# A change to a kernel

A Trainium2 kernel in Tile. Each change is traced through the code before it is run; then its result is given, and at the end why.

## The inputs

From the reference program:

~~~python
D_MODEL = 1024
BATCH = 1
SEQ = 512
DEPTH = 1
HEAD_DIM_A = 64
WIDTH_A = D_MODEL // 2
N_HEADS_A = WIDTH_A // HEAD_DIM_A
HEAD_DIM_B = 64
WIDTH_B = D_MODEL // 2
N_HEADS_B = WIDTH_B // HEAD_DIM_B
CONV_K = 5
CHUNK = 64
N_DIR = 2
N_GROUPS = 4
EXPERTS_PER_GROUP = 8
N_EXPERTS = N_GROUPS * EXPERTS_PER_GROUP
TOP_K = 2
D_EXPERT = D_MODEL // 4
N_MOD = 6
EPS = 1e-6
NEG_INF = -1e30
SPLIT_WIDTHS = (3 * WIDTH_A, WIDTH_A, 2 * N_DIR * N_HEADS_A,
                2 * WIDTH_B, WIDTH_B, WIDTH_B, 2 * N_DIR * N_HEADS_B, 2 * D_MODEL)
D_IN = sum(SPLIT_WIDTHS)
SPLIT_POINTS = tuple(sum(SPLIT_WIDTHS[: i + 1]) for i in range(len(SPLIT_WIDTHS) - 1))
DEPTH_2 = 2
MLA_HEADS = 4
QK_NOPE_DIM = 128
QK_ROPE_DIM = 64
QK_HEAD_DIM = QK_NOPE_DIM + QK_ROPE_DIM
V_HEAD_DIM = 128
Q_LORA_RANK = 256
KV_LORA_RANK = 128
ROPE_THETA = 10000.0
SB_HEADS = 4
SB_HEAD_DIM = 128
D_FF = 2816
CONV_WIDTH = 3
BLOCK_Q = 128
SUB = 16
N_SUB = BLOCK_Q // SUB
MLA_WIDTH = MLA_HEADS * V_HEAD_DIM
def setup_inputs(seed=0):
    out = dict(first_inputs(seed))
    for name, value in second_inputs(seed + 1).items():
        if name != "x":
            out[name + "_2"] = value
    return out
def setup_inputs(seed=0):
    import zlib
    import numpy as np
    out = dict(_drawn_inputs(seed))
    spreads = {}
    factors = {'ada_b': 5.421,
     'norm_mix_g': 8.0,
     'norm_ffn_g': 5.012,
     'gdn_norm_g': 8.0,
     'mlstm_i_bias': 31.403,
     'mlstm_f_bias': 2.734,
     'mlstm_norm_g': 8.0,
     'final_norm_g': 2.78,
     'g_norm1_2': 8.0,
     'b_in_2': 7.641,
     'g_q_lat_2': 8.0,
     'g_kv_lat_2': 8.0,
     'g_q_head_2': 8.0,
     'g_k_head_2': 8.0,
     'g_norm2_2': 6.512,
     'b_conv_2': 7.055}
    for name, (base, spread) in spreads.items():
        noise = np.random.default_rng([zlib.crc32(name.encode()), seed]).standard_normal(out[name].shape)
        drawn = base * np.exp(spread * noise) if base else spread * noise
        out[name] = __import__('jax').numpy.asarray(drawn.astype(out[name].dtype))
    for name, factor in factors.items():
        out[name] = (out[name] * factor).astype(out[name].dtype)
    return out
~~~

## The kernel

This version passes the check below. Parts that the changes do not touch are left out, as marked.

~~~python
import contextlib
import numpy as np
import concourse.bacc as bacc
import concourse.bass as bass
import concourse.tile as tile
from concourse import mybir
from concourse.bass_utils import run_bass_kernel_spmd
F32 = mybir.dt.float32
F32R = mybir.dt.float32r
BF16 = mybir.dt.bfloat16
I32 = mybir.dt.int32
U32 = mybir.dt.uint32
# ... lines 13 to 17 left out
P = 128
T = 512
D = 1024
KD = 8
EPS = 1e-6
NEG = -1.0e30
NMAIN, NEXT = 16, 16
NSLOT = NMAIN + NEXT
# ... lines 26 to 31 left out
def _consts():
    p = np.arange(P)
    same = (p[:, None] // 64) == (p[None, :] // 64)
    parts = [("ident", np.eye(P))]
    parts.append(("nrev", np.where(p[:, None] > p[None, :], -1.0, 0.0)))
# ... lines 37 to 41 left out
    parts.append(("rot", rot))
# ... lines 43 to 45 left out
    parts.append(("sel", sel.reshape(P, 64)))
    parts.append(("row32", np.broadcast_to((p % 32 == 0)[:, None], (P, P))))
    parts.append(("latn", np.where(p < 32, 1 / 256, 1 / 128)[:, None]))
    parts.append(("causal", np.where(p[None, :] <= p[:, None], 0.0, NEG)))
    inv = 1.0 / (np.float32(10000.0) ** (np.arange(32, dtype=np.float32) * np.float32(2.0 / 64)))
    parts.append(("freq", inv.astype(np.float32)[p % 32][:, None]))
# ... lines 52 to 56 left out
    parts += [
# ... lines 58 to 67 left out
    parts += [
# ... lines 69 to 76 left out
    for name, a in parts:
# ... lines 78 to 145 left out
class Build:
# ... lines 147 to 163 left out
    def mm(self, out, lhsT, rhs, start=True, stop=True):
        return self.nc.tensor.matmul(out, lhsT, rhs, start=start, stop=stop)
# ... lines 166 to 176 left out
    def dma(self, q, out, in_):
        return getattr(self.nc, q).dma_start(out, in_)
# ... lines 179 to 200 left out
    def setup(self, ctx):
        tc, nc = self.tc, self.nc
        self.gp = ctx.enter_context(tc.tile_pool(name="gp", bufs=1))
        self.ps = ctx.enter_context(tc.tile_pool(name="ps", bufs=1, space=PSUM))
        self.dp = ctx.enter_context(tc.tile_pool(name="dp", bufs=1, space=DRAM))
# ... lines 206 to 226 left out
    def pd(self, name="pd"):
        return self.ps.tile([P, T], F32, tag="d", bufs=self.ps_d, name=name)
    def pc(self, name="pc"):
        return self.ps.tile([P, T], F32, tag="c", bufs=self.ps_c, name=name)
# ... lines 231 to 270 left out
    def unit(self, key, sel):
# ... lines 272 to 281 left out
        return (i,) + self.ready.pop(i)
# ... lines 283 to 296 left out
    def _ahead(self, i):
        self._loads()
        while self.nsplit < len(self.order_in) and sum(s[0] != "raw" for _, s in self.order_in[i + 1:self.nsplit + 1]) <= self.w_ahead:
# ... lines 300 to 308 left out
            elif self.last[k] == j:
# ... lines 310 to 337 left out
    def fmu(self, key, sel, act, bank=None):
        ps = self.lead_ps.pop((key, sel), None)
        if ps is None:
            u = self.unit(key, sel)
            ps = (bank or self.pd)()
# ... lines 343 to 355 left out
    def lead_g(self, units, act, last=0):
        us = [self.unit(*u) for u in units]
        yield
        ps = [self.pd() for _ in us]
        nk = us[0][1].shape[1]
        def mm(i, k):
            self.mm3(ps[i], us[i][1][:, k, :], us[i][2][:, k, :], act[0][:, k, :], act[1][:, k, :], k == 0, k == nk - 1)
# ... lines 363 to 377 left out
    def ada(self, w, c, bias, out, groups, eng=None):
        for g in groups:
            ps = self.ps.tile([P, T], F32, tag="a", bufs=self.ps_a, name="pa")
            pend = None
            for j in range(9):
                if j < 8:
# ... lines 384 to 392 left out
                    else:
                        h = KD // 2
                        for k in range(h, KD):
                            self.act(t[:, k, :], t[:, k, :], AF.Copy, scale=c[:, k:k + 1])
# ... lines 397 to 411 left out
    def ada_first(self, w, c, bias, out, pool):
        r = pool.tile([P, KD, 32], F32, name="crep")
        self.nc.vector.tensor_copy(r, c.unsqueeze(2).to_broadcast([P, KD, 32]))
        pcol = self.ps.tile([P, T], F32, tag="a", bufs=self.ps_a, name="pa")
# ... lines 416 to 432 left out
    def rsqrt(self, v):
# ... lines 434 to 436 left out
        self.act(y, t, AF.Exp, scale=-0.5)
# ... lines 438 to 450 left out
    def stats_mm(self, ps, k, sq, w=None, n=KD - 1):
# ... lines 452 to 469 left out
        ps = self.pc("pn")
# ... lines 471 to 486 left out
        ps = self.pc(name)
# ... lines 488 to 490 left out
    def modulate(self, xs, rb, A, B, hi, lo, pool):
        nc = self.nc
        pend = None
        for k in range(KD + 1):
            if k < KD:
                t = pool.tile([P, T], F32, tag="md", bufs=4, name="md")
                self.tt(t, xs[k], rb, OP.mult)
                self.act(hi[:, k, :], t, AF.Identity, scale=A[:, k:k + 1], bias=B[:, k:k + 1])
# ... lines 499 to 502 left out
    def proj_norm(self, *args):
        with self.tc.tile_pool(name="pn", bufs=1, reuse_waits="tile") as pool:
            yield from self.proj_norm_in(pool, *args)
    def proj_norm_in(self, pool, units, act, x, gt, A, B, nxt):
# ... lines 507 to 511 left out
        st, pend = self.pc("pst"), None
# ... lines 513 to 519 left out
        pd = [self.pd() for _ in us]
        def mm(ps, u, a, c, ks):
            for k in ks:
                self.mm3(ps[:, c], u[1][:, k, :], u[2][:, k, :], a[0][:, k, c], a[1][:, k, c], k == 0, k == nk - 1)
        def resid(i, c):
            m = m0 + i
            self.stt(x[:, m, c], pd[i][:, c], gt[:, m:m + 1], x[:, m, c], OP.mult, OP.add)
# ... lines 527 to 552 left out
        def subs(n):
            while len(wait) > n:
                k, c, t = wait.pop(0)
                self.stt(lo[:, k, c], t, B[:, k:k + 1], hi[:, k, c].bitcast(F32), OP.add, OP.subtract)
        c, d = C
        for i in range(NL):
            mm(pd[i], us[i], act, c, range(nk))
# ... lines 560 to 567 left out
        for i in range(NL):
            mm(pd[i], us[i], act, d, range(nk))
# ... lines 570 to 574 left out
            elif i == 1:
# ... lines 576 to 583 left out
        pv = [self.pd() for _ in vs]
# ... lines 585 to 643 left out
    def tok_major(self, w, n0, evac, dim=KD):
# ... lines 645 to 647 left out
        for t in range(4):
            if t % 2 == 0:
                ps = self.pd(self.nm("tm"))
# ... lines 651 to 666 left out
    def conv5(self, ps, wname, nt, j, out):
        self.act(out, ps, AF.Copy, scale=self.vc(wname, 2 * nt + j))
# ... lines 669 to 672 left out
    def softplus(self, x, out, mx, tag):
# ... lines 674 to 677 left out
        self.act(e, c, AF.Exp, scale=-1.0)
# ... lines 679 to 692 left out
        ps = self.fm(*self.gate_unit, self.h)
# ... lines 694 to 780 left out
    def gdn_pre(self, qk, v, decay=None):
# ... lines 782 to 790 left out
        for j in range(4):
# ... lines 792 to 795 left out
            self.act(r, r, AF.Exp, scale=-0.5)
# ... lines 797 to 820 left out
    def gdn(self, g, mx, qk, v, Y, Tm, z_d, o_d, side=None, decay=None):
# ... lines 822 to 934 left out
        py = self.pc("pY")
# ... lines 936 to 941 left out
        for d in range(2):
            for par in range(2):
# ... lines 944 to 946 left out
                if par:
                    self.act(dst, src, AF.Copy, scale=-1.0)
# ... lines 949 to 1074 left out
        self.act(sq, of, AF.Square, scale=0.125)
# ... lines 1076 to 1090 left out
    def spill_fm(self, w, n0, nm, dram, conv=None, bias=None):
        for m in range(nm):
# ... lines 1093 to 1096 left out
            elif bias is not None:
                self.ts(st, ps, bias[:, m:m + 1], None, OP.add)
            elif m % 2:
# ... lines 1100 to 1114 left out
    def mlstm_gates(self, gp, mp):
# ... lines 1116 to 1169 left out
        for d in range(2):
            self.act(self.em[:, d], pev[:, d, :, 8 * d:8 * d + 8], AF.Exp, scale=-1.0)
# ... lines 1172 to 1184 left out
    def mlstm(self, mp, qk, v_d, o_d, oh, ol):
# ... lines 1186 to 1214 left out
        for i in range(len(steps) + 1):
# ... lines 1216 to 1229 left out
            if i > 0:
                f, a = steps[i - 1]
                r = rowt.pop(i - 1)
                if a == 0:
                    po = [[self.pc("pm") if hh == 0 else self.pd("pm") for _ in range(2)] for hh in range(2)]
# ... lines 1235 to 1240 left out
                if a == 3:
# ... lines 1242 to 1258 left out
                    out = self.mlstm_out(mp, f, hs, o_d, oh, ol)
# ... lines 1260 to 1267 left out
    def mlstm_out(self, mp, f, hs, o_d, oh, ol):
# ... lines 1269 to 1279 left out
        self.act(e, e, AF.Exp, scale=-1.0)
# ... lines 1281 to 1283 left out
        self.act(sq, hs, AF.Square, scale=0.125)
# ... lines 1285 to 1296 left out
        ps = self.pc("pht")
        for n in range(4):
            self.tr(ps[:, n * P:(n + 1) * P], hv[:, n], self.ident)
        self.act(oh[:, f, :], ps, AF.Copy)
        self.tt(ol[:, f, :], ps, oh[:, f, :].bitcast(F32), OP.subtract)
        yield 0.5
    def gate_loads(self, gate_d, c, pool, ahead=3):
        gt = {}
        def get(m):
# ... lines 1306 to 1309 left out
            self.act(gt[m], gt[m], AF.Tanh, scale=0.5)
# ... lines 1311 to 1319 left out
    def branch_a(self, w, act, ya, gate_d, pool, ahead=3):
        get = self.gate_loads(gate_d, 0, pool, ahead)
        for m in range(KD):
# ... lines 1323 to 1325 left out
            ps = self.pd()
# ... lines 1327 to 1330 left out
    def merge(self, w, act, ya, gate_d, dst, pool):
        get = self.gate_loads(gate_d, 1, pool)
        pend = None
        for m in range(KD):
# ... lines 1335 to 1337 left out
            ps = self.pd()
# ... lines 1339 to 1347 left out
    def merge_split(self, y, yh, yl):
        self.act(yh, y, AF.Copy, scale=0.5)
# ... lines 1350 to 1352 left out
        st, pend = self.pc("pst"), None
# ... lines 1354 to 1363 left out
    def route_start(self, xp, pool, xT, sh, sc, wrt):
# ... lines 1365 to 1381 left out
        self.plt = self.ps.tile([P, T], F32, tag="a", bufs=self.ps_a, name="plt")
# ... lines 1383 to 1388 left out
        def ready(k):
# ... lines 1390 to 1392 left out
            self.act(xa, xT[:, k, :], AF.Copy, scale=A[:, k:k + 1])
# ... lines 1394 to 1402 left out
            else:
                lt = pool.tile([36, T], F32, tag="xa", bufs=2, name="lt")
                self.act(lt, self.plt[0:36, :], AF.Copy)
                pl = self.pl = self.pd("plog")
# ... lines 1407 to 1412 left out
    def route(self, rp):
# ... lines 1414 to 1446 left out
        oh = t("oh", 2, 4, 32)
        for c, q in ((0, q1), (1, q2)):
            tt(oh[:, c].rearrange("p n (g e) -> p n g e", g=4), q.unsqueeze(2).to_broadcast([P, 4, 4, 8]), gb, OP.mult)
        tt(os[:, 0:4], oh[:, 0], oh[:, 1], OP.add)
# ... lines 1451 to 1480 left out
        tt(dots[0], oh, rk.unsqueeze(1).to_broadcast([P, 2, 4, 32]), OP.mult)
# ... lines 1482 to 1488 left out
        tt(dots[1], oh, row(L), OP.mult)
# ... lines 1490 to 1507 left out
        self.tab = self.mg.tile([P, 4, NSLOT], F32, name="tab")
# ... lines 1509 to 1513 left out
        ov, nx, st = t("ov", 32), self.mg.tile([P, 32], F32, name="nx"), self.mg.tile([P, 32], F32, name="nst")
# ... lines 1515 to 1526 left out
        tt(dots[0], oh, row(st), OP.mult)
        ts(fl, fl, 999.0, None, OP.add)
        red(cx, dots[0], axis=AX.X, op=OP.add)
        tt(cx, cx, fl, OP.add)
        self.ext_in = st, nx, cx, px
        nf = t("nf", NMAIN)
        ts(nf, cnt[:, 0:NMAIN], 64.0, None, OP.is_gt)
        self.stt(nf, cnt[:, NMAIN:2 * NMAIN], 64.0, nf, OP.is_gt, OP.max)
        self.need = self.mg.tile([P, NMAIN], I32, name="need")
        nc.vector.tensor_copy(self.need, nf)
    def table_rows(self, hc, hv):
        for c, eng in ((0, None), (1, self.nc.gpsimd)):
            s = slice(4 * c, 4 * c + 4)
            sh = [P, 4, 4, hc.shape[2]]
            self.tt(hv[:, s], hc[:, s].unsqueeze(2).to_broadcast(sh), self.vals[:, s].unsqueeze(3).to_broadcast(sh), OP.mult, eng=eng)
    def table(self, hp, hv, cols):
        pt = self.pc("ptab")
        n = 4 * hv.shape[3]
        for i in range(8):
            self.mm(pt[:, 0:n], hp[i // 4][:, i % 4], hv[:, i].rearrange("p a x -> p (a x)"), i == 0, i == 7)
        pv = pt[:, 0:n].rearrange("p (a x) -> p a x", a=4)
        self.ts(self.ids[:, cols], pv[:, 0, :], OOB, None, OP.add)
        self.nc.vector.tensor_copy(self.tab[:, :, cols], pv)
    def route_extra(self, scratch):
        nc = self.nc
        st, nx, cx, px = self.ext_in
        i128 = self.cc("iota128")
        hp = [a.rearrange("p (n x) -> p n x", n=4) for a in scratch[0:2]]
        for c in range(2):
            self.tt(hp[c], i128.unsqueeze(1).to_broadcast([P, 4, P]), px[:, c].unsqueeze(2).to_broadcast([P, 4, P]), OP.is_equal)
        hc = scratch[2][:, 0:8 * NEXT].rearrange("p (i x) -> p i x", i=8)
        hv = scratch[3][:, 0:32 * NEXT].rearrange("p (i a x) -> p i a x", i=8, a=4)
        self.tt(hc, i128[:, 0:NEXT].unsqueeze(1).to_broadcast([P, 8, NEXT]),
                cx.rearrange("p c n -> p (c n)").unsqueeze(2).to_broadcast([P, 8, NEXT]), OP.is_equal)
        self.table_rows(hc, hv)
        self.ext_in = st, nx, hp, hv, scratch
    def route_extra2(self):
        nc = self.nc
        st, nx, hp, hv, scratch = self.ext_in
        i128 = self.cc("iota128")
        self.table(hp, hv, slice(NMAIN, NSLOT))
        st, nx = [v[0:1, :].unsqueeze(1).to_broadcast([1, NEXT, 32]) for v in (st, nx)]
        col = i128[0:1, 0:NEXT].unsqueeze(2).to_broadcast([1, NEXT, 32])
        a, b = [v[0:1, 0:NEXT * 32].rearrange("p (x e) -> p x e", e=32) for v in scratch[0:2]]
        self.tt(a, st, col, OP.is_le)
        self.tt(b, st, nx, OP.add)
        self.tt(b, b, col, OP.is_gt)
        self.tt(a, a, b, OP.mult)
        self.tt(a, a, i128[0:1, 0:32].unsqueeze(1).to_broadcast([1, NEXT, 32]), OP.mult)
        ef = self.mg.tile([1, NEXT + 1], F32, name="xe")
        nc.vector.tensor_reduce(ef[:, 0:NEXT], a, axis=AX.X, op=OP.add)
        nc.vector.tensor_reduce(ef[:, NEXT:], self.ext_in[1][0:1, :], axis=AX.X, op=OP.add)
        self.ext = self.mg.tile([1, NEXT + 1], I32, name="moe_ext")
        nc.vector.tensor_copy(self.ext, ef)
    def gather(self, idx, i):
        x = self.xg[i % len(self.xg)]
        self.nc.gpsimd.indirect_dma_start(out=x, out_offset=None, in_=self.xa_d, in_offset=bass.IndirectOffsetOnAxis(ap=idx, axis=0),
                                          bounds_check=T - 1, oob_is_err=False)
        return x
    def moe_xt(self, mp, x):
        xt = mp.tile([P, KD, P], F32, tag="xt", bufs=2, name="xt")
        xv = x.rearrange("p (q k) -> p k q", k=KD)
        for b in range(2):
            ps = self.pc("pxt")
            for k in range(4):
                self.tr(ps[:, k * P:(k + 1) * P], xv[:, 4 * b + k, :], self.ident)
            self.tt(xt[:, 4 * b:4 * b + 4, :], ps.rearrange("p (k t) -> p k t", k=4),
                    self.b8[:, 4 * b:4 * b + 4].unsqueeze(2).to_broadcast([P, 4, P]), OP.add)
        return xt
    def moe_up(self, ps, xt, gu, k, parts):
        for i, r, n in parts:
            self.mm(ps[i][r:r + n, :], xt[:, k, r:r + n], gu[i][:, :, k, :], k == 0, k == KD - 1)
    def moe_act(self, s, ps, w, rows):
        self.act(s[rows], ps[rows, 0:256], AF.Silu)
        self.stt(s[rows], s[rows], w[rows], ps[rows, 256:512], OP.mult, OP.mult)
    def moe_st(self, mp, ss):
        n = len(ss)
        pt = self.pc("pst")
        for i, s in enumerate(ss):
            sv = s.rearrange("p (q k) -> p k q", k=2)
            for k in range(2):
                self.tr(pt[:, (2 * i + k) * P:(2 * i + k + 1) * P], sv[:, k, :], self.ident)
# ... lines 1609 to 1621 stand in the diff
                    part(k, narrow, False, False)
        part(1, wide, False, True)
        ys = []
        for py in pys:
            yh, yl = [mp.tile([P, T], F32R, tag="y", bufs=4, name=n) for n in ("yh", "yl")]
            self.act(yh, py, AF.Copy)
            self.tt(yl, py, yh.bitcast(F32), OP.subtract)
            ys.append((yh, yl))
        return ys
    def moe_hot(self, tok):
        oh = self.gp.tile([P, T], F32R, tag="sq", bufs=2, name="toh")
        self.ts(oh, self.tokens, tok, None, OP.is_equal)
        return oh
    def moe_back(self, y, oh, h, ks):
        for j in ks:
            k, s = 4 * h + j, slice(j * P, (j + 1) * P)
            ps = self.pc("pb")
            self.mm(ps, y[0][:, s], oh, True, False)
            self.mm(ps, y[1][:, s], oh, False, True)
            x = self.mx[:, k, :]
            self.stt(x, ps, self.mgt[:, k:k + 1], x, OP.mult, OP.add)
    def moe_ring(self, mw, wg, wu, wd, gu_bufs, dn_bufs):
        self.gus, self.dns = {}, {}
        def gu(e, _, eng):
            t = mw.tile([P, 2, KD, 256], F32, tag="gu", bufs=gu_bufs, name="gu")
            self.dma(eng, t[:, 0], wg[e].rearrange("(p k) f -> p k f", k=KD))
            self.dma(eng, t[:, 1], wu[e].rearrange("(p k) f -> p k f", k=KD))
            self.gus[e] = t
        def dn(e, h, eng):
            t = mw.tile([P, 2, T], F32, tag="dn", bufs=dn_bufs, name="dn")
            self.dma(eng, t, wd[e].rearrange("(p k) d -> p k d", k=2)[:, :, h * T:(h + 1) * T])
            self.dns[e, h] = t
        queue, n = [], [0, 0]
        for c in range(NMAIN + 1):
            for f, c_, h in ((gu, c, 0), (dn, c - 1, 0), (dn, c - 1, 1)):
                if 0 <= c_ < NMAIN:
                    for i in range(2):
                        queue.append((f, n[f is dn], c_ + 16 * i, h))
                        n[f is dn] += 1
        def pump(nu, nd, top=99, eng="sync"):
            while queue and top and queue[0][1] < (nd + dn_bufs if queue[0][0] is dn else nu + gu_bufs):
                f, _, e, h = queue.pop(0)
                f(e, h, eng)
                top -= 1
        return pump
    def moe_rows(self, mp):
        nc = self.nc
        self.xg = [mp.tile([P, D], F32, name=f"xg{i}") for i in range(3)]
        for x in self.xg:
            nc.gpsimd.memset(x, 0.0)
        self.sA = [self.gp.tile([P, 256], F32, tag="adacc", bufs=2, name=f"sa{i}") for i in range(2)]
        self.sB = [mp.tile([P, 256], F32, name=f"sb{i}") for i in range(2)]
        for i in range(2):
            nc.gpsimd.memset(self.sA[i][96:128] if i == 0 else self.sA[i][32:64], 0.0)
            nc.gpsimd.memset(self.sB[i][0:32] if i == 0 else self.sB[i][64:96], 0.0)
        self.zero = mp.tile([P, T], BF16, name="zero")
        nc.gpsimd.memset(self.zero, 0.0)
        self.tokens = mp.tile([P, T], F32, name="tokens")
        for i in range(4):
            self.ts(self.tokens[:, i * P:(i + 1) * P], self.cc("iota128"), i * P - OOB, None, OP.add, eng=nc.gpsimd)
    def moe(self, mp, pump, tab_d):
        tab, ids = self.tab, self.ids
        n = NMAIN
        rows = ((slice(0, 64), slice(64, 96)), (slice(32, 64), slice(64, 128))), ((slice(0, 32), slice(64, 128)), (slice(0, 64), slice(96, 128)))
        parts = ((((0, 0, 64), (1, 64, 64)), ((0, 64, 32), (1, 32, 32))), (((1, 0, 64), (0, 64, 64)), ((0, 0, 32), (1, 96, 32))))
        g, xt, ps, s, st, y, oh, need = {}, {}, {}, {}, {}, {}, {}, {}
# ... lines 1688 to 1744 stand in the diff
        ext = self.ext
        n = nc.values_load(ext[0:1, NEXT:NEXT + 1], min_val=0, max_val=NEXT)
        with tc.For_i(0, n, 1) as i:
            e = nc.sync.value_load(ext[0:1, bass.ds(i, 1)], min_val=0, max_val=31)
            gu = mw.tile([P, 2, KD, 256], F32, tag="gu", bufs=gu_bufs, name="gux")
            self.dma("sync", gu[:, 0], wg[bass.ds(e, 1)].rearrange("o (p k) f -> p (o k) f", k=KD))
            self.dma("sync", gu[:, 1], wu[bass.ds(e, 1)].rearrange("o (p k) f -> p (o k) f", k=KD))
            dn = [mw.tile([P, 2, T], F32, tag="dn", bufs=dn_bufs, name="dnx") for _ in range(2)]
            for h in range(2):
                self.dma("sync", dn[h], wd[bass.ds(e, 1)].rearrange("o (p k) d -> p (o k) d", k=2)[:, :, h * T:(h + 1) * T])
            tab = mp.tile([P, 4], F32, tag="tabx", bufs=1, name="tabx")
            self.dma("sync", tab, tab_d[:, :, bass.ds(i + NMAIN, 1)].rearrange("p c o -> p (c o)"))
            ids = mp.tile([P, 1], U32, tag="idsx", bufs=1, name="idsx")
            self.ts(ids, tab[:, 0:1], OOB, None, OP.add)
            w = mp.tile([P, 1], F32, tag="wx", bufs=1, name="wx")
            self.tt(w, tab[:, 1:2], tab[:, 2:3], OP.add)
            x = self.gather(ids, 0)
            self.act(x, x, AF.Copy, scale=tab[:, 3:4])
            xt = self.moe_xt(mp, x)
            ps = self.pd("pgx")
            for k in range(KD):
                self.moe_up([ps], xt, [gu], k, [(0, 0, P)])
            s = self.sA[0]
            self.moe_act(s, ps, w, slice(0, P))
            st = self.moe_st(mp, [s])
            ys = self.moe_down(mp, st, [[d] for d in dn], [(0, 0, P)])
            oh = self.moe_hot(tab[:, 0:1])
            for h in range(2):
                self.moe_back(ys[h], oh, h, range(4))
    def moe_block(self, xT, gt, wg, wu, wd, gu_bufs=6, dn_bufs=8):
        tc = self.tc
        self.mx, self.mgt = xT, gt
        tab_d = self.dp.tile([P, 4, NSLOT], F32, name="tab_d")
        with tc.tile_pool(name="mw", bufs=1, reuse_waits="tile") as mw, tc.tile_pool(name="mg", bufs=1, reuse_waits="tile") as mg:
            pump = self.moe_ring(mw, wg, wu, wd, gu_bufs, dn_bufs)
            pump(0, 0, 7)
            self.mg = mg
            self.moe_rows(mg)
            with tc.tile_pool(name="rp", bufs=1, reuse_waits="tile") as rp:
                self.route(rp)
            with tc.tile_pool(name="mp", bufs=1, reuse_waits="tile") as mp:
                self.moe(mp, pump, tab_d)
                self.moe_extra(mp, mw, wg, wu, wd, tab_d, gu_bufs, dn_bufs)
    def moe_end(self, xT, g, sc, sh):
        tc, nc = self.tc, self.nc
        gf = self.vc("g_fin")
        xs = [xT[:, k, :] for k in range(KD)]
        A = self.gain(g, sc)
        Ag = self.gp.tile([P, KD], F32, name="Ag")
        self.tt(Ag, A, gf, OP.mult)
        g2 = self.gp.tile([P, KD], F32, name="gfin2")
        self.tt(g2, gf, gf, OP.mult)
        w2 = self.gp.tile([P, 1], F32, name="gfin2d")
        self.ts(w2, g2[:, KD - 1:KD], 1.0 / D, None, OP.mult)
        with tc.tile_pool(name="md", bufs=1, reuse_waits="tile") as mc:
            s1, s2 = self.pc("pn"), self.pc("pn")
            sq = []
            for k in range(KD):
                q = mc.tile([P, T], F32, name=f"sqg{k}")
                if k % 2:
                    self.act(q, xs[k], AF.Square)
                else:
                    self.tt(q, xs[k], xs[k], OP.mult)
                sq.append(q)
            self.prime()
            for a, z in ((0, 4), (4, KD - 1)):
                for k in range(a, z):
                    self.stats_mm(s1, k, sq[k])
                for k in range(a, z):
                    self.stats_mm(s2, k, sq[k], g2[:, k:k + 1])
            p2 = self.pc("pn2")
            parts = [self.gp.tile([P, T], F32, tag="sq", bufs=2, name="part") for _ in range(2)]
            nc.vector.tensor_copy(parts[0], s1)
            self.act(parts[1], s2, AF.Copy)
            for i in range(2):
                self.stats_cols(p2, 8 * i, parts[i], sq[KD - 1], w2 if i else None)
            m = self.gp.tile([P, 2, 4], F32, name="m2")
            pv = p2[:, 0:16].rearrange("p (a i n) -> p i a n", a=2, i=2)
            nc.vector.tensor_copy(m, pv[:, 0])
            self.tt(m, m, pv[:, 1], OP.add)
# ... lines 1825 to 1871 left out
    def rms4(self, groups, scale):
        A = self.al
        n = 32 * len(groups)
        ps = self.pc("prr")
# ... lines 1876 to 1880 left out
        self.ts(v, ps[0:n], scale, EPS, OP.mult, OP.add)
        self.act(t, v, AF.Ln)
        self.act(y, t, AF.Exp, scale=-0.5)
# ... lines 1884 to 1891 left out
        ps = self.pc("pr4")
# ... lines 1893 to 1917 left out
    def mla(self, l, o):
# ... lines 1919 to 1924 left out
        with self.tc.tile_pool(name="al", bufs=1, reuse_waits="tile") as self.al:
            yield from self.mla_qkv(l, qn, qr, kn, kp, v)
        with self.tc.tile_pool(name="ae", bufs=1, reuse_waits="tile") as self.al:
# ... lines 1928 to 2018 left out
    def mla_attend(self, qn, qr, kn, kp, v, o):
# ... lines 2020 to 2022 left out
        for h in range(5):
            pp = []
            for n in range(4):
# ... lines 2026 to 2041 left out
                if pend is not None:
                    hp, es = pend
                    if n == 0:
                        po = self.pd("po")
# ... lines 2046 to 2062 left out
        ps = self.pc("prot")
# ... lines 2064 to 2068 left out
    def stick(self, q, k, v, o):
        nc, A = self.nc, self.ap
        pend = None
        for h in range(5):
            zs, ls = [], []
            acc = None
            if h < 4:
                for n in (3, 2, 1, 0):
# ... lines 2077 to 2082 left out
                    self.act(e[:, c:], e[:, c:], AF.Exp, scale=-1.0)
# ... lines 2084 to 2107 left out
            if pend is not None:
                hp, az = pend
                po = self.pd("pso")
# ... lines 2111 to 2116 left out
    def ffn(self, l, xT, gt, yh, yl, pool):
# ... lines 2118 to 2128 left out
        def half(i, which, between):
            j = i + NF * which
            ps = self.fm(*self.half_of(wu, 2816 * which, i), self.h)
            between()
            t = pool.tile([P, T], F32, tag="cv", bufs=4, name="cv")
            self.act(t, ps, AF.Identity, scale=self.vc(wc, 88 + j), bias=self.vc(bc, j))
# ... lines 2135 to 2163 left out
    def attention(self, l, fill_extra=None):
# ... lines 2165 to 2167 left out
        with tc.tile_pool(name="ap", bufs=1, reuse_waits="tile") as ap:
# ... lines 2169 to 2175 left out
            with tc.tile_pool(name="am", bufs=1, reuse_waits="tile") as am:
                self.ap = am
                fill = self.drive(self.mla(l, om), fill)
            with tc.tile_pool(name="as", bufs=1, reuse_waits="tile") as am:
# ... lines 2180 to 2187 left out
    def merged(self, l, gate_d, yh, yl, gt, xd, xT, A, B):
        tc, nc = self.tc, self.nc
        hi, lo = self.h
        with tc.tile_pool(name="my", bufs=1, reuse_waits="tile") as my:
# ... lines 2192 to 2218 left out
    def mixer(self, mod0, mod1, px):
# ... lines 2220 to 2223 left out
        with tc.tile_pool(name="x0", bufs=1, reuse_waits="tile") as x0:
# ... lines 2225 to 2268 left out
        with tc.tile_pool(name="mb", bufs=1, reuse_waits="tile") as mb:
            with tc.tile_pool(name="ms", bufs=1, reuse_waits="tile") as ms:
# ... lines 2271 to 2274 left out
                with tc.tile_pool(name="mq", bufs=1, reuse_waits="tile") as mq:
# ... lines 2276 to 2281 left out
                with tc.tile_pool(name="mx", bufs=1, reuse_waits="tile") as mx:
# ... lines 2283 to 2303 left out
            oh, ol = [ph.enter_context(tc.tile_pool(name=n, bufs=1, side="right", reuse_waits="tile")).tile([P, 4, T], F32R, name=n)
# ... lines 2305 to 2309 left out
            with tc.tile_pool(name="mp", bufs=1, reuse_waits="tile") as mp:
                fill = self.chain(fill, self.branch_in(oa_d, hi, lo), place(), self.branch_a("wa", (hi[:, 0:4], lo[:, 0:4]), ya, mg_d, mp, 2))
                fill = self.drive(self.mlstm(mp, qk, v_d, o_d, oh, ol), fill)
                self.drain(fill)
        with tc.tile_pool(name="mr", bufs=1, reuse_waits="tile") as mr:
            with ph:
# ... lines 2316 to 2321 left out
                self.drain(self.merge("wb", (oh, ol), ya, mg_d, dst, mr))
# ... lines 2323 to 2331 left out
    def run(self, ctx):
# ... lines 2333 to 2356 left out
        for l in range(2):
            mod = mods[1 + l]
            gate_d = self.attention(l, self.ada("ada1", c2, self.vc("ada_b1"), mods[1], (1, 2), self.nc.gpsimd) if l == 0 else None)
            with tc.tile_pool(name="yp", bufs=1, reuse_waits="tile") as yp:
                yh, yl = [yp.tile([P, KD, T], F32R, name=n) for n in ("fyh", "fyl")]
                with tc.tile_pool(name="xq", bufs=1, reuse_waits="tile") as xq:
# ... lines 2363 to 2372 left out
def _build(tc, I, O, order):
    with contextlib.ExitStack() as ctx:
        b = Build(tc, I, O, order)
        b.ps_d, b.ps_c, b.ps_a = 3, 4, 1
# ... lines 2377 to 2420 left out
~~~

## The check

Each version is built for the chip and then run in the instruction-level simulator with its race detector on. The run must end, and the outputs must be finite and agree with the reference within bounds. A version can fail by a data race, a semaphore race, a deadlock, NaN or inf, wrong values, a read of memory that it has not written, or a refusal by the build. The simulator fills memory that was never written with NaN and refuses most reads of bytes that still belong to an earlier tile. Tile gives a tile its slot at its first write; tiles of one tag take their slots in the order in which the code first writes them, while other ready work may be reordered; a deadlock over slots is found when the kernel is built.

## Change 1, to the kernel above

~~~diff
--- before.py
+++ after.py
@@ -1609,13 +1609,15 @@
         st = self.gp.tile([P, T], F32, tag="mt", bufs=2, name="st").rearrange("p (k t) -> p k t", t=P)
         self.nc.vector.tensor_copy(st[:, 0:2 * n], pt[:, 0:2 * n * P].rearrange("p (k t) -> p k t", t=P))
         return st
-    def moe_down(self, mp, st, dn, wide, narrow=(), need=None):
+    def moe_down(self, mp, st, dn, wide, narrow=(), need=None, between=None):
         pys = [self.pc("py") for _ in dn]
         def part(k, parts, start, stop):
             for py, d in zip(pys, dn):
                 for i, r, n in parts:
                     self.mm(py[r:r + n], st[:, 2 * i + k, r:r + n], d[i][:, k, :], start, stop)
         part(0, wide, True, False)
+        if between is not None:
+            between()
         if narrow:
             with self.tc.If(need > 0):
                 for k in range(2):
@@ -1688,57 +1690,58 @@
         def scale(x):
             if x < n:
                 self.act(g[x], g[x], AF.Copy, scale=tab[:, 3, x:x + 1])
-        def start(x):
-            if x == 0:
-                scale(x)
+        def rows_of(x):
             xt[x] = self.moe_xt(mp, g.pop(x))
             if x + 3 < n:
                 g[x + 3] = self.gather(ids[:, x + 3:x + 4], x + 3)
             need[x] = self.nc.tensor.value_load(self.need[0:1, x:x + 1])
-            ps[x] = [self.pd("pgA"), self.pd("pgB") if x % 2 == 0 else self.ps.tile([P, T], F32, tag="a", bufs=self.ps_a, name="pgB")]
         def narrow(x):
-            with self.tc.If(need[x] > 0) as c:
+            with self.tc.If(need[x] > 0):
                 for k in range(KD):
                     self.moe_up(ps[x], xt[x], gus, k, parts[x % 2][1])
-            with c.Else():
-                for i, r, m in parts[x % 2][1]:
-                    self.mm(ps[x][i][r:r + m, :], self.zero[:, 0:m], self.zero)
         for x in range(3):
             g[x] = self.gather(ids[:, x:x + 1], x)
         pump(0, 0, eng="gpsimd")
-        start(0)
+        banks = [[self.pd("pgA"), self.pd("pgB")], [self.pd("pgA"), self.ps.tile([P, T], F32, tag="a", bufs=self.ps_a, name="pgB")]]
+        for x in range(2):
+            for i, r, m in parts[x][1]:
+                self.mm(banks[x][i][r:r + m, :], self.zero[:, 0:m], self.zero)
+        scale(0)
+        rows_of(0)
         scale(1)
         for x in range(n + 2):
             gus = [self.gus[x + 16 * i] for i in range(2)] if x < n else None
+            if x < n:
+                ps[x] = banks[x % 2]
             for k in range(KD):
                 if x < n:
                     self.moe_up(ps[x], xt[x], gus, k, parts[x % 2][0])
                 if k == 1 and 0 < x <= n:
                     st[x - 1] = self.moe_st(mp, s.pop(x - 1))
-                for j in ((), range(k - 1, k), range(6, KD))[min(k, 1) + k // 7] if x > 1 else ():
-                    self.moe_back(y[x - 2][j // 4], oh[x - 2], j // 4, (j % 4,))
+                if k == 4 and x + 1 < n:
+                    rows_of(x + 1)
+                    scale(x + 2)
+                    if x == 1:
+                        self.route_extra2()
+                        self.dma("scalar", tab_d, tab)
+                if k in (1, 4) and x > 1:
+                    self.moe_back(y[x - 2][k // 4], oh[x - 2], k // 4, range(4))
+            if 0 < x <= n:
+                c = x - 1
+                y[c] = self.moe_down(mp, st.pop(c), [[self.dns[c + 16 * e, h] for e in range(2)] for h in range(2)],
+                                     *parts[c % 2], need[c], (lambda: narrow(x)) if x < n else None)
+                oh[c] = self.moe_hot(tab[:, 0, c:c + 1])
+            elif x == 0:
+                narrow(0)
             if x < n:
-                narrow(x)
                 i = x % 2
                 s[x] = self.sA[i], self.sB[i]
                 for e in range(2):
                     for r in rows[i][e]:
                         self.moe_act(s[x][e], ps[x][e], tab[:, 1 + e, x:x + 1], r)
                 del ps[x], xt[x]
-            if x + 1 < n:
-                start(x + 1)
-            if x + 2 < n:
-                scale(x + 2)
             if x == 0:
                 self.route_extra([mp.tile([P, T], F32, tag="y", bufs=4, name="xs") for _ in range(4)])
-            if x == 1:
-                self.route_extra2()
-                self.dma("scalar", tab_d, tab)
-            if 0 < x <= n:
-                c = x - 1
-                y[c] = self.moe_down(mp, st.pop(c), [[self.dns[c + 16 * e, h] for e in range(2)] for h in range(2)],
-                                     *parts[c % 2], need[c])
-                oh[c] = self.moe_hot(tab[:, 0, c:c + 1])
             pump(2 * (x + 1), 4 * x)
     def moe_extra(self, mp, mw, wg, wu, wd, tab_d, gu_bufs, dn_bufs):
         nc, tc = self.nc, self.tc
~~~

### Trace

1. The hunks, in order.
- Hunk 1: `moe_down` gains `between`, called after `part(0, wide, True, False)`. Touches the two `py` tiles (tag "c", `ps_c` = 4).
- Hunk 2a: `start` becomes `rows_of`, without `scale` and without allocating `ps[x]` (tags "d", "a").
- Hunk 2b: `narrow` loses its `Else`, the zero matmuls.
- Hunk 2c: `banks` is allocated once, three "d" tiles and one "a" tile, and the narrow rows are zeroed once.
- Hunk 2d: in the k loop, `rows_of(x + 1)`, `scale(x + 2)`, `route_extra2` and the `tab_d` DMA move to k == 4; `moe_back` runs four at a time at k = 1 and 4 (tags "c", "xt", `xg`).
- Hunk 2e: `moe_down` (tag "y") and `moe_hot` (tag "sq") move ahead of `moe_act`, with `narrow(x)` as `between`; `pump` is unchanged.

2. Do the permanent banks fit? `b.ps_d, b.ps_c, b.ps_a = 3, 4, 1` gives 8 banks. `banks` holds three "d" and one "a", each first written by the zero matmuls: (0,64,32) and (1,32,32) for pair 0, (0,0,32) and (1,96,32) for pair 1. Inside the loop `moe_xt`, `moe_st`, `moe_down`, `moe_back` and `table` all use `pc`. The next `pd`, "pgx", comes in `moe_extra`, after the last `moe_act` at x = 15. Both tags are exactly full and nothing else asks for them.

3. Are the narrow rows defined when `need[x]` is 0? For even x the wide parts write bank A rows 0:64 and bank B rows 64:128; `moe_act` also reads A rows 64:96 and B rows 32:64. These were zeroed once by `self.mm(banks[x][i][r:r + m, :], self.zero[:, 0:m], self.zero)`, start and stop set, all 512 columns. The Trainium skill (PSUM — Partial Sum Buffer) states that a first matmul clears the written-bits, not the data, and only in the quadrants it writes. So the wide `k == 0` matmul on rows 0:64 leaves rows 64:96 intact, and every row read has been written.

4. What if an earlier slot took the branch? With `need[0]` > 0 and `need[2]` = 0, rows 64:96 of bank A hold slot 0's gate and up values at x = 2. They are finite, so `s[2]` is finite there, possibly nonzero. `moe_st` transposes those rows into columns 64:96 of `st` block i = 0. The wide part `(0, 0, 64)` of `moe_down` takes `st[:, 2 * i + k, 0:64]` only; columns 64:96 of that block are read solely under `self.tc.If(need > 0)` with the same `need[c]`. Odd slots mirror this: wide (1,0,64), (0,64,64), narrow (0,0,32), (1,96,32). The stale values reach no `py`. When the branch is taken, `k == 0` sets start and overwrites them.

5. Does `between` break the open `py` groups? `narrow(x)` writes `ps[x]`, tags "d" and "a", while both `py` are live "c" tiles in other banks, so its start flags clear none of their bits. The `If` block allocates no tile and reads `xt[x]` and `gus`, written earlier. The lambda is called in the same trip, so `x` and `gus` are current. Both `py` are first written by `part(0, wide, True, False)`, outside any conditional.

6. Tag "y", 4 slots: can the moved `moe_down` deadlock? At x = 0 the four "xs" tiles fill the tag. `route_extra2` reads scratch 0, 1 and 3 and now runs at x = 1, k = 4. `y[0]`, four tiles, is written after that k loop, so the scratch readers come first. For x = 2, `y[0][0]` is read at k = 1 (`k // 4` = 0, columns 0..3), `y[0][1]` at k = 4 (h = 1), then `y[1]` is written. At x = 16 `y[15]` is written, and x = 17 reads it. Each tenant's readers precede the next tenant's writes, and all eight `mx` rows are updated per slot.

7. Tag "c", 4 slots, at a middle trip x = 5: pst, four pb (k = 1), two pxt, four pb (k = 4), two py. Each pst, pb and pxt is evacuated by a vector instruction that follows it directly in the code. At most the two `py` stay live together, and their evacuation needs "y" slots freed as in step 6. No cycle forms.

8. Tag "xt", 2 slots: `xt[x + 1]` is written at k = 4 of trip x while `xt[x]` is live. It takes the slot of `xt[x - 1]`, last read by `narrow(x - 1)` in trip x − 1. Two slots suffice. Tag "mt": `st[x - 1]` is written at k = 1 and consumed by `moe_down` in the same trip. Tag "sq": `oh[c]` is written at the end of trip c + 1 and read in c + 2, when `oh[c + 1]` joins it; two slots hold both.

9. Is every gathered block scaled once before its transposes? Order: `scale(0)`, `rows_of(0)` (gather 3 into `xg[0]`), `scale(1)`; trip 0: `rows_of(1)` (gather 4), `scale(2)`; trip 1: `rows_of(2)`, `scale(3)`; trip 13: `rows_of(14)`, `scale(15)`; trip 14: `rows_of(15)`, and `scale(16)` is stopped by `if x < n`. Each gather into `xg[i % 3]` follows the transposes of the previous content in `moe_xt`, a write after read on one tile that Tile orders.

10. `sA`/`sB` and bank reuse. `s[x - 1]` is read by `moe_st` at trip x, k = 1, and the same buffers are next written by `moe_act` at x + 1. `moe_act(x)` follows `narrow(x)` in both branches (`between`, or `elif x == 0`). The wide matmuls at x + 2 overwrite `banks[x % 2]` after the Silu and `stt` reads of trip x; both accesses are on the same tile, so Tile places the wait.

11. `pump(2 * (x + 1), 4 * x)` still closes the trip. By then the "gu" tiles of slots 0..x have had their last reader, `narrow(x)`, and the "dn" tiles of slots 0..x − 1 theirs, `moe_down(c = x − 1)`. The counts match. `dns` for slot 0 (indices 0..3, below `dn_bufs` = 8) are queued before trip 1 needs them.

12. `self.dma("scalar", tab_d, tab)` directly follows `route_extra2`, whose `table` writes columns 16:32 of `tab`. `need[x + 1]` is loaded by `value_load` earlier, so one more register is live at a time; the Trainium skill does not say how many the tensor sequencer has.

13. Weighing. No step ends in a failure. The riskiest new access is the read by `moe_act` of narrow PSUM rows that no matmul of the current trip wrote. The one-time zero matmuls over `parts[x][1]` make them written, and `self.tc.If(need > 0)` in `moe_down` keeps stale values out of the result. The lesser risks are a second conditional inside the open `py` group and PSUM tiles living across many conditionals. The forecast is a pass.

Verdict before the run: it passes the check (chance of passing: 80 in 100).

### Result

The version passed the check. It also gave the right result on a Trainium2 chip.

## Why change 1 passed

A near version read memory that it had not written, or went out of bounds:

~~~text
RuntimeError: Attempt to read data for psum tensor pgA_6749 (id: 297) accessed memory that's potentially conflicting with
  - pgA_6533 (line 228, 
~~~

From that version to this one:

~~~diff
--- before.py
+++ after.py
@@ -1696,9 +1696,4 @@
                 g[x + 3] = self.gather(ids[:, x + 3:x + 4], x + 3)
             need[x] = self.nc.tensor.value_load(self.need[0:1, x:x + 1])
-        def banks(x):
-            ps[x] = [self.pd("pgA"), self.pd("pgB") if x % 2 == 0 else self.ps.tile([P, T], F32, tag="a", bufs=self.ps_a, name="pgB")]
-            if x < 2:
-                for i, r, m in parts[x][1]:
-                    self.mm(ps[x][i][r:r + m, :], self.zero[:, 0:m], self.zero)
         def narrow(x):
             with self.tc.If(need[x] > 0):
@@ -1708,4 +1703,8 @@
             g[x] = self.gather(ids[:, x:x + 1], x)
         pump(0, 0, eng="gpsimd")
+        banks = [[self.pd("pgA"), self.pd("pgB")], [self.pd("pgA"), self.ps.tile([P, T], F32, tag="a", bufs=self.ps_a, name="pgB")]]
+        for x in range(2):
+            for i, r, m in parts[x][1]:
+                self.mm(banks[x][i][r:r + m, :], self.zero[:, 0:m], self.zero)
         scale(0)
         rows_of(0)
@@ -1714,5 +1713,5 @@
             gus = [self.gus[x + 16 * i] for i in range(2)] if x < n else None
             if x < n:
-                banks(x)
+                ps[x] = banks[x % 2]
             for k in range(KD):
                 if x < n:
~~~

The weak point is `moe_act` reading the narrow rows once the `Else` zero matmuls are gone. Even slots read bank A rows 64:96 and bank B rows 32:64; odd slots read A 0:32 and B 96:128. When `need[x]` is 0, no matmul of that trip writes them.

They stay written because `banks` is allocated once, zeroed under those four tiles, and reused by `ps[x] = banks[x % 2]`. The Trainium skill (PSUM — Partial Sum Buffer) states that a first matmul clears written-bits, not data, so the rows keep finite values. `moe_down` takes them only under `self.tc.If(need > 0)`.

The near version called `banks(x)` in every trip with `x < n`, making new tiles, and zeroed only `if x < 2:`. From x = 2 a new pgA with the branch skipped has narrow rows that still belong to an earlier tile. The deciding rule is the check's: the simulator refuses such a read. The message shows `pgA_6749` conflicting with `pgA_6533`, likely slot 2 over slot 0; it names no slot. In the original kernel, fresh tiles were protected by the `Else`, which wrote those rows under each new tile whose branch was skipped. The near version on a chip: not run.

The trace in hindsight. Steps 3 and 4 decided it: the narrow rows are zeroed once in permanent tiles, and stale values are gated in `moe_down`. Step 13 credits the zero matmuls, which the near version also had for x < 2; the single allocation of `banks` is what separates the two. Step 12 is false in "one more register is live at a time": before the change `start(x + 1)` loaded `need[x + 1]` while `need[x - 1]` and `need[x]` were still pending, so three are live in both versions. Step 7's "vector instruction" rested on the left-out `tt` and `stt`. The build, the simulator run and the chip run settle step 13's doubts about conditionals for these inputs.

To carry over. When the `Else` that fills PSUM rows is replaced by a one-time fill, check that every later unconditional read uses the same tile that was filled, not a new tile of the tag. Check also that stale values reach the result only under the same condition.
